# A change to a kernel

A Trainium2 kernel in Tile for eight cores. Each change is traced through the code before it is run; then its result is given, and at the end why.

## The inputs

From the reference program:

~~~python
D_MODEL = 1024
BATCH = 1
SEQ = 512
DEPTH = 1
GRID_W = 64
N_MEM = 256
HEAD_DIM = 64
MIX_WIDTH = D_MODEL
POOL_WIDTH = MIX_WIDTH // 4
POOL_WINDOWS = (2, 4, 8, 16)
POOL_GROUP = POOL_WIDTH // len(POOL_WINDOWS)
MLSTM_WIDTH = MIX_WIDTH // 4
MLSTM_HEADS = MLSTM_WIDTH // HEAD_DIM
MLSTM_CHUNK = 128
MLSTM_CONV = 5
ATTN_Q_WIDTH = MIX_WIDTH // 2
ATTN_Q_HEADS = ATTN_Q_WIDTH // HEAD_DIM
ATTN_KV_HEADS = ATTN_Q_HEADS // 4
ATTN_KV_WIDTH = ATTN_KV_HEADS * HEAD_DIM
Q_BLOCK = 128
ROPE_THETA = 10000.0
IN_SPLITS = (POOL_WIDTH, MLSTM_WIDTH, MLSTM_WIDTH, MLSTM_WIDTH, MLSTM_WIDTH,
             2 * MLSTM_HEADS, 2 * MLSTM_HEADS, ATTN_Q_WIDTH, ATTN_KV_WIDTH, ATTN_KV_WIDTH)
IN_COLS = sum(IN_SPLITS)
CA_HEADS = 4
CA_WIDTH = D_MODEL // 2
CA_HEAD_DIM = CA_WIDTH // CA_HEADS
N_EXPERTS = 16
EC_CAPACITY_FACTOR = 2
D_FF_EXPERT = 2 * D_MODEL
EPS = 1e-6
kernel_name = 'hybrid_pool_mlstm_gqa_ec_encoder'
F32 = jnp.float32
_drawn_inputs = setup_float32
def setup_float32(seed: int = 0) -> dict:
    key = jax.random.key(0)
    ks = jax.random.split(key, 24)
    nrm = lambda k, shape, scale: jax.random.normal(k, shape, F32) * scale
    gain = lambda k, shape: 1.0 + 0.05 * jax.random.normal(k, shape, F32)
    gate_b = jnp.concatenate([nrm(ks[7], (DEPTH, 2 * MLSTM_HEADS), 0.1),
                              3.0 + nrm(ks[8], (DEPTH, 2 * MLSTM_HEADS), 0.5)], axis=-1)
    return {
        'x': nrm(ks[0], (BATCH, SEQ, D_MODEL), 1.0),
        'mem': nrm(ks[1], (BATCH, N_MEM, D_MODEL), 1.0),
        'norm_mix_g': gain(ks[2], (DEPTH, D_MODEL)),
        'w_in': nrm(ks[3], (DEPTH, D_MODEL, IN_COLS), D_MODEL ** -0.5),
        'pool_w': nrm(ks[4], (DEPTH, len(POOL_WINDOWS), POOL_GROUP, POOL_GROUP), POOL_GROUP ** -0.5),
        'pool_scale': gain(ks[5], (DEPTH, POOL_WIDTH)),
        'mlstm_conv_w': nrm(ks[6], (DEPTH, MLSTM_CONV, 2 * MLSTM_WIDTH), MLSTM_CONV ** -0.5),
        'mlstm_gate_b': gate_b,
        'mlstm_norm_g': gain(ks[9], (DEPTH, MLSTM_WIDTH)),
        'q_norm_g': gain(ks[10], (DEPTH, HEAD_DIM)),
        'k_norm_g': gain(ks[11], (DEPTH, HEAD_DIM)),
        'w_out': nrm(ks[12], (DEPTH, MIX_WIDTH, D_MODEL), MIX_WIDTH ** -0.5),
        'norm_mem_g': gain(ks[13], (DEPTH, D_MODEL)),
        'ca_wq': nrm(ks[14], (DEPTH, D_MODEL, CA_WIDTH), D_MODEL ** -0.5),
        'ca_wkv': nrm(ks[15], (DEPTH, D_MODEL, 2 * CA_WIDTH), D_MODEL ** -0.5),
        'ca_wo': nrm(ks[16], (DEPTH, CA_WIDTH, D_MODEL), CA_WIDTH ** -0.5),
        'norm_ffn_g': gain(ks[17], (DEPTH, D_MODEL)),
        'router_w': nrm(ks[18], (DEPTH, D_MODEL, N_EXPERTS), D_MODEL ** -0.5),
        'expert_w_gu': nrm(ks[19], (DEPTH, N_EXPERTS, D_MODEL, 2 * D_FF_EXPERT), D_MODEL ** -0.5),
        'expert_w_down': nrm(ks[20], (DEPTH, N_EXPERTS, D_FF_EXPERT, D_MODEL), D_FF_EXPERT ** -0.5),
        'final_norm_g': gain(ks[21], (D_MODEL,)),
    }
def setup_float32(seed=0):
    import zlib
    import numpy as np
    out = dict(_drawn_inputs(seed))
    spreads = {}
    factors = {'mlstm_norm_g': 3.432,
     'q_norm_g': 8.0,
     'k_norm_g': 8.0,
     'norm_mem_g': 5.399,
     'norm_ffn_g': 3.335}
    for name, (base, spread) in spreads.items():
        noise = np.random.default_rng([zlib.crc32(name.encode()), seed]).standard_normal(out[name].shape)
        drawn = base * np.exp(spread * noise) if base else spread * noise
        out[name] = jnp.asarray(drawn.astype(out[name].dtype))
    for name, factor in factors.items():
        out[name] = (out[name] * factor).astype(out[name].dtype)
    return out
def setup_inputs():
    return {k: jnp.asarray(v).astype(jnp.bfloat16) for k, v in setup_float32(0).items()}
~~~

## The kernel

This version passes the check below. Parts that the changes do not touch are left out, as marked.

~~~python
import math
import numpy as np
import ml_dtypes
import concourse.bass as bass
from concourse import mybir
AF = mybir.ActivationFunctionType
ALU = mybir.AluOpType
BF = mybir.dt.bfloat16
F32 = mybir.dt.float32
X = mybir.AxisListType.X
EPS = 1e-6
G8 = [list(range(8))]
NB1 = 5
NB2 = 9
NB3 = 3
def input_shard_spec():
    ax = ("core_a", "core_b", "hbm")
    return {
        "expert_w_gu": (None, ax, None, None),
        "expert_w_down": (None, ax, None, None),
    }
def _tables():
    t = np.arange(512)
    rows, cols = t // 64, t % 64
    inv = 10000.0 ** (-np.arange(16) / 16.0)
    ang = np.concatenate([rows[:, None] * inv, cols[:, None] * inv], axis=-1)
    p = np.arange(128)
    f = (p % 64) // 2
    cos = np.cos(ang)[:, f].T.astype(np.float32)
    sin = np.sin(ang)[:, f].T.astype(np.float32)
    rot = np.zeros((128, 128), np.float32)
    for i in range(64):
        rot[2 * i + 1, 2 * i] = -1.0
        rot[2 * i, 2 * i + 1] = 1.0
    blk = np.zeros((128, 128), np.float32)
    blk[:64, :64] = 1
    blk[64:, 64:] = 1
    tri = (p[:, None] < p[None, :]).astype(np.float32)
    tin = (p[:, None] <= p[None, :]).astype(np.float32)
    consts = np.concatenate([np.eye(128, dtype=np.float32), rot, blk, tri, tin, tin.T], axis=1).astype(ml_dtypes.bfloat16)
    rt = (f < 16)[:, None]
    rope = np.concatenate([cos[:, ::64] * rt, cos[:, :64] * ~rt, sin[:, ::64] * rt, sin[:, :64] * ~rt], axis=1).astype(np.float32)
    pc = np.zeros((8, 128, 8), np.float32)
    icnt = np.zeros((8, 64, 256), np.float32)
    for r in range(8):
        g, half = r % 4, r // 4
        w = (2, 4, 8, 16)[g]
        pc[r, :, 0] = 256.0 * half
        pc[r, :, 1 + g] = 1.0
        tt = np.arange(256) + 256 * half
        lo = np.clip(tt - w // 2, 0, 512)
        hi = np.clip(tt + w // 2, 0, 512)
        icnt[r] = (1.0 / (hi - lo))[None, :]
    return consts, rope, pc, icnt
def kernel(tc, ins, outs):
    nc = tc.nc
    v, s, g, te = nc.vector, nc.scalar, nc.gpsimd, nc.tensor
    consts_np, rope_np, pc_np, icnt_np = _tables()
    consts_d = nc.inline_tensor(consts_np)
    rope_d = nc.inline_tensor(rope_np)
    pc_d = nc.inline_tensor(pc_np)
    icnt_d = nc.inline_tensor(icnt_np)
    pid = nc.partition_id()
    hh = pid % 4
    half = pid // 4
    x_d = ins["x"][0]
    w_in = ins["w_in"][0]
    from contextlib import ExitStack
    with ExitStack() as es:
        keep = es.enter_context(tc.sbuf_pool(name="keep", bufs=1))
        kwx = es.enter_context(ExitStack())
        kw = kwx.enter_context(tc.sbuf_pool(name="kw", bufs=1, side="right"))
        wp1 = es.enter_context(tc.sbuf_pool(name="wp1", bufs=1))
        pp = es.enter_context(tc.psum_pool(name="pp", bufs=1))
        def ps1(name, shape=(128, 512), dt=F32):
            return pp.tile(list(shape), dt, name=name, tag="p1", bufs=5)
        def ps3(name, shape=(128, 512), dt=F32):
            return pp.tile(list(shape), dt, name=name, tag="p3", bufs=3)
        ph1 = es.enter_context(ExitStack())
        ee = ph1.enter_context(tc.sbuf_pool(name="ee", bufs=1))
        e1 = ph1.enter_context(tc.sbuf_pool(name="e1", bufs=1))
        s.preload_act_table_set("natural_log_exp_and_others")
        xs_ = ee.tile([128, 4, 1024], BF, name="x_tok")
        cstb = keep.tile([128, 768], BF, name="cstb")
        s.dma_start(out=cstb[:, 0:128], in_=consts_d[:, 0:128])
        for i in range(2):
            (nc.sync, s)[i].dma_start(out=xs_[:, 2 * i:2 * i + 2, :], in_=x_d[i * 256:(i + 1) * 256, :].rearrange("(a p) d -> p a d", p=128))
        g8 = e1.tile([8, 128], BF, name="g8")
        s.dma_start(out=g8[:], in_=ins["norm_mix_g"][0].rearrange("(k p) -> k p", p=128))
        s.dma_start(out=cstb[:, 128:768], in_=consts_d[:, 128:768])
        identb = cstb[:, 0:128]
        trib = cstb[:, 384:512]
        def seg(dst, col):
            nc.sync.dma_start(out=dst, in_=w_in[:, col].rearrange("(k p) c -> p k c", p=128))
        def ds(a, n):
            return bass.ds(a, n)
        WC = ee.tile([128, 8, 3, 128], BF, name="WC")
        WV = ee.tile([128, 8, 144], BF, name="WV")
        seg(WC[:, :, 1, 0:64], ds(hh * 64 + 256, 64))
        seg(WC[:, :, 1, 64:128], ds(hh * 64 + 512, 64))
        seg(WV[:, :, 64:128], ds(hh * 64 + 768, 64))
        seg(WV[:, :, 128:144], slice(1280, 1296))
        seg(WV[:, :, 0:64], ds(half * 64 + 1936, 64))
        seg(WC[:, :, 0, 0:64], ds(pid * 64 + 1296, 64))
        seg(WC[:, :, 0, 64:128], ds(half * 64 + 1808, 64))
        seg(WC[:, :, 2, 64:128], ds(hh * 64 + 0, 64))
        seg(WC[:, :, 2, 0:64], ds(hh * 64 + 1024, 64))
        rope = e1.tile([128, 1024], F32, name="rope")
        ropec = e1.tile([128, 2, 72], F32, name="ropec")
        nc.sync.dma_start(out=ropec[:], in_=rope_d[:, :].rearrange("p (a b) -> p a b", a=2))
        pct = e1.tile([128, 8], F32, name="pct")
        g.dma_start(out=pct[:], in_=pc_d[ds(pid, 1), :, :].rearrange("o p c -> p (o c)"))
        icnt = e1.tile([128, 256], F32, name="icnt")
        g.dma_start(out=icnt[64:128, :], in_=icnt_d[ds(pid, 1), :, :].rearrange("o p c -> p (o c)"))
        g24 = e1.tile([24, 128], BF, name="g24")
        small_b = e1.tile([128, 16], BF, name="small_b")
        v.memset(small_b[:], 0.0)
        qn = ins["q_norm_g"][0].rearrange("(p o) -> p o", o=1)
        kn = ins["k_norm_g"][0].rearrange("(p o) -> p o", o=1)
        g.dma_start(out=small_b[0:64, 0:1], in_=qn)
        g.dma_start(out=small_b[64:128, 0:1], in_=kn)
        cw = ins["mlstm_conv_w"][0]
        g.dma_start(out=small_b[0:64, 1:6], in_=cw[:, ds(hh * 64, 64)].rearrange("k c -> c k"))
        g.dma_start(out=small_b[64:128, 1:6], in_=cw[:, ds(hh * 64 + 256, 64)].rearrange("k c -> c k"))
        mgb = e1.tile([128, 64], BF, name="mgb")
        g.dma_start(out=mgb[:], in_=ins["mlstm_norm_g"][0:1, ds(hh * 64, 64)].to_broadcast([128, 64]))
        g.dma_start(out=small_b[64:128, 6:7], in_=ins["pool_scale"][0][ds(hh * 64, 64)].rearrange("(p o) -> p o", o=1))
        for i, src in enumerate((ins["norm_mem_g"][0], ins["norm_ffn_g"][0], ins["final_norm_g"])):
            g.dma_start(out=g24[8 * i:8 * i + 8, :], in_=src.rearrange("(k p) -> k p", p=128))
        gb_b = e1.tile([128, 16], BF, name="gb_b")
        g.dma_start(out=gb_b[:], in_=ins["mlstm_gate_b"][0:1, :].to_broadcast([128, 16]))
        pw_b = e1.tile([128, 64], BF, name="pw_b")
        g.dma_start(out=pw_b[64:128, :], in_=ins["pool_w"][0][ds(hh, 1), :, :].rearrange("o c e -> c (o e)"))
        memb = e1.tile([128, 1024], BF, name="memb")
        nc.sync.dma_start(out=memb[:], in_=ins["mem"][0][ds(half * 128, 128), :])
        wkv = e1.tile([128, 8, 2, 128], BF, name="wkv")
        for i in range(2):
            nc.sync.dma_start(out=wkv[:, :, i, :], in_=ins["ca_wkv"][0][:, ds(hh * 128 + 512 * i, 128)].rearrange("(k p) c -> p k c", p=128))
        xo = e1.tile([64, 1024], BF, name="xo")
        nc.sync.dma_start(out=xo[:], in_=x_d[ds(pid * 64, 64), :])
        WA = kw.tile([128, 4, 1024], BF, name="WA")
        WB = kw.tile([128, 4, 1024], BF, name="WB")
        wo_d = ins["w_out"][0]
        nc.sync.dma_start(out=WB[0:64], in_=wo_d[256:512, :].rearrange("(h p) n -> p h n", p=64))
        nc.sync.dma_start(out=WB[64:128], in_=wo_d[0:256, :].rearrange("(h p) n -> p h n", p=64))
        nc.sync.dma_start(out=WA[:], in_=wo_d[512:1024, :].rearrange("(q j) n -> q j n", j=4))
        WQ = kw.tile([128, 8, 512], BF, name="WQ")
        nc.sync.dma_start(out=WQ[:], in_=ins["ca_wq"][0].rearrange("(k p) c -> p k c", p=128))
        rw_b = keep.tile([128, 8, 16], BF, name="rw_b")
        g.dma_start(out=rw_b[:], in_=ins["router_w"][0].rearrange("(k p) e -> p k e", p=128))
        gu_d, wd_d = ins["expert_w_gu"][0], ins["expert_w_down"][0]
        chunks = {}
        order = []
        for e in range(2):
            for q in range(4):
                order.append(("g", e, q))
                order.append(("u", e, q))
        for q in range(4):
            for e in range(2):
                order.append(("d", e, q))
        prev = []
        nld = [0]
        wp2 = [None, None]
        def more(n=1):
            for _ in range(n):
                i = nld[0]
                if i >= len(order):
                    return
                nld[0] += 1
                kind, e, q = order[i]
                if NB1 + NB2 <= i < NB1 + NB2 + NB3:
                    pool, tag, nb = wp2[1], "w3", NB3
                elif i < NB1 or NB1 + NB2 + NB3 <= i < 2 * NB1 + NB2 + NB3:
                    pool, tag, nb = wp1, "w1", NB1
                else:
                    pool, tag, nb = wp2[0], "w2", NB2
                if kind == "d":
                    t = pool.tile([128, 16, 256], BF, name=f"w_{kind}{e}{q}", tag=tag, bufs=nb)
                    src = wd_d[e][:, q * 256:(q + 1) * 256].rearrange("(c p) n -> p c n", p=128)
                else:
                    t = pool.tile([128, 8, 512], BF, name=f"w_{kind}{e}{q}", tag=tag, bufs=nb)
                    off = q * 512 + (2048 if kind == "u" else 0)
                    src = gu_d[e][:, off:off + 512].rearrange("(k p) f -> p k f", p=128)
                nh = t.shape[1] // 2
                for z in range(2):
                    ins_ = nc.sync.dma_start(out=t[:, z * nh:(z + 1) * nh, :], in_=src[:, z * nh:(z + 1) * nh, :])
                    if len(prev) >= 3:
                        tc.add_manual_dep(ins_.ins, prev[-3].ins.name, mybir.DependencyInfo(mybir.DependencyClass.Sync, mybir.DependencyReason.DATA), reason="throttle")
                    prev.append(ins_)
                chunks[order[i]] = t
        more(NB1)
        identf_t = keep.tile([128, 128], F32, name="identf")
        cst = e1.tile([128, 512], F32, name="cst")
        g.tensor_copy(identf_t[:], cstb[:, 0:128])
        g.tensor_copy(cst[:, 0:256], cstb[:, 128:384])
        g.tensor_copy(cst[:, 256:512], cstb[:, 512:768])
        identf = identf_t[:]
        rotm = cst[:, 0:128]
        blk = cst[:, 128:256]
        tinf = cst[:, 256:384]
        tinb = cst[:, 384:512]
        onesf = keep.tile([128, 128], F32, name="onesf")
        v.memset(onesf[:], 1.0)
        onesb = keep.tile([128, 128], BF, name="onesb")
        v.memset(onesb[:], 1.0)
        epst = keep.tile([128, 1], F32, name="epst")
        v.memset(epst[:], EPS)
        wsrc = e1.tile([128, 512], BF, name="wsrc", tag="P", bufs=4)
# ... lines 209 to 212 left out
        gains = keep.tile([128, 4, 8], F32, name="gains")
# ... lines 214 to 216 left out
        small = e1.tile([128, 16], F32, name="small")
        iota64 = keep.tile([128, 64], F32, name="iota64")
        YA = e1.tile([64, 8, 2, 64], BF, name="YA")
        YB = e1.tile([128, 8, 2, 64], BF, name="YB")
        ssq = e1.tile([128, 4], F32, name="ssq")
        xh = ee.tile([128, 8, 512], BF, name="xh")
        xl = ee.tile([128, 8, 512], BF, name="xl")
        g.tensor_copy(small[:], small_b[:])
        g.tensor_single_scalar(small[0:64, 0:1], small[0:64, 0:1], 0.125, ALU.mult)
        qk = e1.tile([128, 516], F32, name="qk")
        g.memset(qk[:, 0:2], 0.0)
        g.memset(qk[:, 514:516], 0.0)
        gbf = e1.tile([128, 16], F32, name="gbf")
        g.tensor_copy(gbf[:], gb_b[:])
        pwf = e1.tile([128, 64], F32, name="pwf")
        g.tensor_copy(pwf[64:128, :], pw_b[64:128, :])
        uo = e1.tile([128, 272], F32, name="uo")
        g.memset(uo[64:128, :], 0.0)
        Gp = e1.tile([128, 4, 2, 32], F32, name="Gp")
        g.memset(Gp[:], 0.0)
        zc = e1.tile([64, 1], F32, name="zc")
        g.memset(zc[:], 0.0)
        mhalf = keep.tile([128, 1], F32, name="mhalf")
        g.memset(mhalf[:], -0.5)
        tiny = keep.tile([128, 1], F32, name="tiny")
        g.memset(tiny[:], 1e-36)
        selt = e1.tile([64, 2, 128], BF, name="selt")
# ... lines 244 to 246 left out
        selc = e1.tile([64, 2], BF, name="selc")
# ... lines 248 to 250 left out
        mkd = e1.tile([128, 2, 2, 256], BF, name="mkd")
# ... lines 252 to 258 left out
        vh = e1.tile([128, 4, 64], BF, name="vh")
        vl = e1.tile([128, 4, 64], BF, name="vl")
        mv = e1.tile([128, 4, 65], F32, name="mv")
# ... lines 262 to 266 left out
        nidb = keep.tile([128, 128], BF, name="nidb")
# ... lines 268 to 273 left out
        ET = mybir.EngineType
        ms1.enter_context(tc.manual_schedule(engines={nc.tensor.engine, nc.vector.engine, nc.scalar.engine}))
        def s5(name, dt=F32):
            return e1.tile([128, 512], dt, name=name, tag="s512", bufs=9)
        def square(i):
            scr = ee.tile([128, 1024], BF, name="sqscr", tag="sqs")
            s.activation(scr[:], xs_[:, i, :], AF.Square, accum_out=ssq[:, i:i + 1])
        square(0)
        square(1)
        for k in range(8):
            pt = (ps1 if k < 5 else ps3)(f"xT{k}", (128, 512), BF)
            for i in range(4):
                te.transpose(pt[:, i * 128:(i + 1) * 128], xs_[:, i, k * 128:(k + 1) * 128], identb)
# ... lines 287 to 290 left out
        def proj(c, p=None, part=(0, 1)):
            p = p or ps1(f"proj{c}")
            for z in part:
                for k in range(8):
                    te.matmul(p[:], lhsT=WC[:, k, c, :], rhs=(xh, xl)[z][:, k, :], start=(z == 0 and k == 0), stop=(z == 1 and k == 7))
            return p
        p2 = proj(1)
        rcol = e1.tile([128, 4], F32, name="rcol")
        s.activation(rcol[:], ssq[:], AF.Ln, bias=epst[:], scale=1.0 / 1024)
        s.activation(rcol[:], rcol[:], AF.Exp, scale=-0.5)
        m64 = e1.tile([128, 4], BF, name="m64")
# ... lines 302 to 305 left out
        rb = e1.tile([128, 512], F32, name="rb")
# ... lines 307 to 313 left out
        vall = e1.tile([128, 4, 144], F32, name="vall")
# ... lines 315 to 320 left out
        def vsc(z):
            v.tensor_tensor(vall[:, 2 * z:2 * z + 2, :], pvs[z][:, :, 0:144], rcol[:, 2 * z:2 * z + 2].unsqueeze(2).to_broadcast([128, 2, 144]), ALU.mult)
# ... lines 323 to 330 left out
        G16 = e1.tile([128, 4, 16], F32, name="G16")
        v.tensor_tensor(G16[:], vall[:, :, 128:144], gbf[:].unsqueeze(1).to_broadcast([128, 4, 16]), ALU.add)
        Gs4 = e1.tile([128, 4, 4], F32, name="Gs4")
        v.tensor_copy(Gs4[:].unsqueeze(3), G16[:].rearrange("p i (a b) -> p i a b", b=4)[:, :, :, ds(hh, 1)])
        ab = e1.tile([128, 4, 2], F32, name="ab")
# ... lines 336 to 339 left out
        lf = e1.tile([128, 2, 4], F32, name="lf")
        v.scalar_tensor_tensor(lf[:].rearrange("p d i -> p i d"), Gs4[:, :, 2:4], 0.0, ab[:], ALU.min, ALU.subtract)
        lfs = e1.tile([128, 2, 5], F32, name="lfs")
# ... lines 343 to 351 left out
        MK = e1.tile([128, 512], BF, name="MK")
        MQ = e1.tile([128, 256], BF, name="MQ")
        MQL = e1.tile([128, 256], BF, name="MQL")
# ... lines 355 to 377 left out
        KVs = e1.tile([128, 2, 128], F32, name="KVs")
# ... lines 379 to 381 left out
        Mr = e1.tile([64, 512], F32, name="Mr", tag="s512", bufs=9)
        v.tensor_tensor_scan(Mr[0:32, :], zc[0:32, 0:1].to_broadcast([32, 512]), pg[0:32, :], 0.0, ALU.max, ALU.max)
        v.tensor_tensor_scan(Mr[32:64, ::-1], zc[32:64, 0:1].to_broadcast([32, 512]), pg[32:64, ::-1], 0.0, ALU.max, ALU.max)
        MOb = e1.tile([64, 256], BF, name="MOb")
        v.tensor_copy(MOb[:], Mr[0:64, ds(half * 256, 256)])
        Fo = e1.tile([128, 2, 2], F32, name="Fo")
        v.tensor_copy(Fo[:], pF[:, :, ds(half2, 2)].rearrange("p d i -> p i d"))
        Gg = e1.tile([128, 3, 2], F32, name="Gg")
# ... lines 390 to 402 left out
        memT = e1.tile([128, 8, 128], BF, name="memT", tag="s512", bufs=9)
# ... lines 404 to 411 left out
        QQ = e1.tile([128, 512], BF, name="QQ")
        KK = e1.tile([128, 512], BF, name="KK")
        QL = e1.tile([128, 512], BF, name="QL")
# ... lines 415 to 435 left out
        argt = [e1.tile([128, 2, 256], F32, name=f"arg{d}") for d in range(3)]
        def exparg(d):
            for j in range(2):
                s.activation(argt[d][:, j, :], pA[d][:, j, :], AF.Exp, bias=Gg[:, d, j:j + 1])
        nmx = [e1.tile([128, 1], F32, name=f"nmx{i}") for i in range(4)]
        rsm = [e1.tile([128, 1], F32, name=f"rsm{i}") for i in range(4)]
        Ps_ = [None] * 4
        def score(i):
            sc = ps3(f"sc{i}")
            te.matmul(sc[:], lhsT=QQ[:, i * 128:(i + 1) * 128], rhs=KK[:], start=True, stop=False)
            te.matmul(sc[:], lhsT=QL[64:128, i * 128:(i + 1) * 128], rhs=KK[64:128, :], start=False, stop=True)
            return sc
        def softm(i, sc):
            v.tensor_reduce(nmx[i][:], sc[:], X, ALU.max, negate=True)
            P = e1.tile([128, 512], BF, name=f"P{i}", tag="P", bufs=4)
            s.activation(P[:], sc[:], AF.Exp, bias=nmx[i][:], accum_out=rsm[i][:])
            Ps_[i] = P
        def psc_(i):
            v.reciprocal(rsm[i][:], rsm[i][:])
            v.tensor_single_scalar(Ps_[i][:], Ps_[i][:], rsm[i][:], ALU.mult)
        def amul(d):
            v.tensor_tensor(argt[d][:], argt[d][:], pSs[d // 2][:], ALU.mult)
# ... lines 458 to 474 left out
        def pvm(d, blocks, j0, dsl, first=False, last=False):
            for n, (qb, jj) in enumerate(blocks):
                te.matmul(pO[:, qb, dsl, :], lhsT=argt[d][:, jj, qb * 128:(qb + 1) * 128], rhs=mv[:, ds(j0 + jj, 1), :].rearrange("p o c -> p (o c)"),
                          start=(first and n == 0), stop=(last and n == len(blocks) - 1))
# ... lines 479 to 486 left out
        fm = e1.tile([128, 2, 2], F32, name="fm")
# ... lines 488 to 490 left out
        PP = e1.tile([128, 4, 272], F32, name="PP")
        pl = e1.tile([128, 256], F32, name="pl")
# ... lines 493 to 498 left out
        PT = e1.tile([128, 4, 512], BF, name="PT")
        pkv = ps1("pkv", (128, 2, 128))
        pav = ps1("pav", (64, 512))
        def ptr(i):
            ptp = ps3(f"ptp{i}", (128, 4, 128), BF)
            for j in range(4):
                te.transpose(ptp[:, j, :], Ps_[i][:, j * 128:(j + 1) * 128], identb)
            (s.copy if i % 2 == 0 else v.tensor_copy)(PT[:, :, i * 128:(i + 1) * 128], ptp[:])
        def pvi(i):
            n = 0
            for VV in (vh, vl):
                for j in range(4):
                    te.matmul(pav[:, i * 128:(i + 1) * 128], lhsT=VV[:, j, :], rhs=PT[:, j, i * 128:(i + 1) * 128], start=(n == 0), stop=(n == 7))
                    n += 1
# ... lines 513 to 515 left out
        rd = e1.tile([128, 2, 2], F32, name="rd")
# ... lines 517 to 519 left out
        hs = e1.tile([128, 2, 2, 64], F32, name="hs")
        v.tensor_tensor(hs[:], pO[:, :, :, 0:64], rd[:].unsqueeze(3).to_broadcast([128, 2, 2, 64]), ALU.mult)
        hsum = e1.tile([128, 2, 64], F32, name="hsum")
        v.tensor_tensor(hsum[:], hs[:, :, 0, :], hs[:, :, 1, :], ALU.add)
        ptr(1)
        hsq = e1.tile([128, 2, 64], F32, name="hsq")
        hss = e1.tile([128, 2], F32, name="hss")
# ... lines 527 to 536 left out
        gate = e1.tile([128, 2, 64], F32, name="gate")
# ... lines 538 to 550 left out
        yt = e1.tile([128, 2, 2, 64], BF, name="yt")
# ... lines 552 to 554 left out
        def yaw(z):
            zs = slice(4 * z, 4 * z + 4)
            pz = pav[:, z * 256:(z + 1) * 256].rearrange("p (S t) -> p S t", S=4)
            s.copy(YA[:, zs, 0, :], pz)
            v.tensor_tensor(YA[:, zs, 1, :], pz, YA[:, zs, 0, :], ALU.subtract)
# ... lines 560 to 562 left out
        ypl = e1.tile([128, 4, 64], F32, name="ypl")
# ... lines 564 to 579 left out
        KVg = keep.tile([128, 8, 2, 128], F32, name="KVg")
        RA = keep.tile([128, 4, 128], BF, name="RA")
        RB = keep.tile([128, 8, 128], BF, name="RB")
        with tc.collective(replica_groups=G8, shared_outs=[RA[:], RB[:], KVg[:]], sems=3) as cc:
            ib = cc.remote_dma_broadcast_einops(RB[:], YB[:].rearrange("p S a t -> p S (a t)"), remote_sem=cc.sems[1], rearrange="R P S F -> S P R F")
            ia = cc.remote_dma_broadcast_einops(RA[:], YA[:].rearrange("p S a t -> p S (a t)"), remote_sem=cc.sems[0], rearrange="R (p j) S x -> S (R p) j x", sizes={"j": 4})
            ik = cc.remote_dma_broadcast_einops(KVg[:].rearrange("p r a b -> p r (a b)"), KVs[:].rearrange("p a b -> p (a b)"), remote_sem=cc.sems[2], repeat="R p f -> S p R f")
            cc.wait_inc(cc.sems[1], ib, acquire=[RB[:]])
            cc.wait_inc(cc.sems[0], ia, acquire=[RA[:]])
            cc.wait_inc(cc.sems[2], ik, acquire=[KVg[:]])
        xoT = keep.tile([128, 8, 64], F32, name="xoT")
        pxo = ps1("pxo", (128, 8, 64), BF)
# ... lines 592 to 599 left out
        wp2[0] = es.enter_context(tc.sbuf_pool(name="wp2", bufs=1, reuse_waits="tile"))
        keep2 = es.enter_context(tc.sbuf_pool(name="keep2", bufs=1, reuse_waits="tile"))
        WO = keep2.tile([128, 4, 1024], BF, name="WO")
        more(3)
        nc.sync.dma_start(out=WO[:], in_=ins["ca_wo"][0].rearrange("(h p) n -> p h n", p=128))
        more(NB2 - 3)
        ph2 = es.enter_context(ExitStack())
# ... lines 607 to 609 left out
        Vh = e2.tile([128, 8, 128], BF, name="Vh")
        Vl = e2.tile([128, 8, 128], BF, name="Vl")
        g.tensor_copy(Vh[:], KVg[:, :, 1, :])
        g.tensor_tensor(Vl[:], KVg[:, :, 1, :], Vh[:], ALU.subtract)
        RBs = e2.tile([128, 4, 128], BF, name="RBs")
# ... lines 615 to 624 left out
                                      start=(first and n == 0 and m == 0), stop=(not first and n == 7 and m == 3))
                            n += 1
        def gb(i, z):
            return gains[:, i, hv[z]].unsqueeze(2).to_broadcast([128, 4, 64])
        x1T = [e2.tile([128, 4, 64], F32, name=f"x1T{z}") for z in range(2)]
        hg = [e2.tile([128, 4, 64], F32, name=f"hg{z}") for z in range(2)]
        hgh = [e2.tile([128, 4, 64], BF, name=f"hgh{z}") for z in range(2)]
        hgl = [e2.tile([128, 4, 64], BF, name=f"hgl{z}") for z in range(2)]
        sq2 = [e2.tile([128, 4, 64], BF, name=f"sq2{z}") for z in range(2)]
        for z in range(2):
            v.tensor_tensor(x1T[z][:], px1[z][:], xoT[:, hv[z], :], ALU.add)
            v.tensor_tensor(hg[z][:], x1T[z][:], gb(1, z), ALU.mult)
            s.copy(hgh[z][:], hg[z][:])
            v.tensor_tensor(hgl[z][:], hg[z][:], hgh[z][:], ALU.subtract)
        for z in range(2):
            s.activation(sq2[z][:], x1T[z][:], AF.Square)
        pq = ps1("pq", (128, 4, 64))
        n = 0
        for z, hl in ((0, hgh), (0, hgl), (1, hgh), (1, hgl)):
            for h in range(4):
                for k in range(4):
                    te.matmul(pq[:, h, :], lhsT=WQ[:, 4 * z + k, h * 128:(h + 1) * 128], rhs=hl[z][:, k, :], start=(n == 0 and h == 0 and k == 0), stop=(n == 3 and k == 3 and h == 3))
            n += 1
        kwx.close()
        wp2[1] = es.enter_context(tc.sbuf_pool(name="wp3", bufs=1, side="right", reuse_waits="tile"))
        more(NB3)
        def rstd_mm(sqs, nm):
            p = ps1(f"pst_{nm}", (64, 1))
            for k in range(8):
                te.matmul(p[:], lhsT=sqs[k // 4][:, k % 4, :], rhs=onesb[:, 0:1], start=(k == 0), stop=(k == 7))
            return p
        def rstd_act(p, nm):
            r = e2.tile([64, 1], F32, name=f"r_{nm}")
            s.activation(r[:], p[:], AF.Ln, bias=epst[0:64, :], scale=1.0 / 1024)
            s.activation(r[:], r[:], AF.Exp, scale=-0.5)
            return r
        pr2 = rstd_mm(sq2, "n2")
        cq = e2.tile([128, 4, 64], F32, name="cq")
        v.tensor_copy(cq[:, 0:2], pq[:, 0:2])
        s.copy(cq[:, 2:4], pq[:, 2:4])
        r2 = rstd_act(pr2, "n2")
        r2s = e2.tile([64, 1], F32, name="r2s")
        v.tensor_single_scalar(r2s[:], r2[:], 128 ** -0.5, ALU.mult)
        psc = [ps1(f"psc{z}", (64, 256)) for z in range(4)]
        nmc = [e2.tile([64, 1], F32, name=f"nmc{h}") for h in range(4)]
        Pc = [e2.tile([64, 256], BF, name=f"Pc{h}") for h in range(4)]
        pct_ = ps3("pcT", (128, 8, 64), BF)
        PcT = e2.tile([128, 8, 64], BF, name="PcT")
        for h in range(4):
            for mh in range(2):
                te.matmul(psc[h][:, mh * 128:(mh + 1) * 128], lhsT=cq[:, h, :], rhs=KVg[:, mh * 4 + h, 0, :], start=True, stop=True)
        for h in range(4):
            v.tensor_reduce(nmc[h][:], psc[h][:], X, ALU.max, negate=True)
            v.tensor_single_scalar(nmc[h][:], nmc[h][:], r2s[:], ALU.mult)
            s.activation(Pc[h][:], psc[h][:], AF.Exp, bias=nmc[h][:], scale=r2s[:])
            for mh in range(2):
                te.transpose(pct_[:, mh * 4 + h, :], Pc[h][:, mh * 128:(mh + 1) * 128], identb[0:64, 0:64])
        v.tensor_copy(PcT[:], pct_[:])
        pcd = ps1("pcd", (128, 4, 64))
        pco = ps1("pco", (128, 4, 64))
        for h in range(4):
            for mh in range(2):
                te.matmul(pcd[:, h, :], lhsT=onesb[:], rhs=PcT[:, mh * 4 + h, :], start=(mh == 0), stop=(mh == 1))
        rD = e2.tile([128, 4, 64], F32, name="rD")
        s.activation(rD[:], pcd[:], AF.Ln)
        s.activation(rD[:], rD[:], AF.Exp, scale=-1.0)
        for h in range(4):
            n = 0
            for VV in (Vh, Vl):
                for mh in range(2):
                    te.matmul(pco[:, h, :], lhsT=VV[:, mh * 4 + h, :], rhs=PcT[:, mh * 4 + h, :], start=(n == 0), stop=(n == 3))
                    n += 1
        oT = e2.tile([128, 4, 64], F32, name="oT")
        oh = e2.tile([128, 4, 64], BF, name="oh")
        ol = e2.tile([128, 4, 64], BF, name="ol")
        v.tensor_tensor(oT[:], pco[:], rD[:], ALU.mult)
        v.tensor_copy(oh[:], oT[:])
        v.tensor_tensor(ol[:], oT[:], oh[:], ALU.subtract)
        px2 = [ps3(f"px2{z}", (128, 4, 64)) for z in range(2)]
        x2T = keep2.tile([128, 8, 64], F32, name="x2T")
        h3 = [e2.tile([128, 4, 64], F32, name=f"h3{z}") for z in range(2)]
        sq3 = [e2.tile([128, 4, 64], BF, name=f"sq3{z}") for z in range(2)]
        h3h = [e2.tile([128, 4, 64], BF, name=f"h3h{z}") for z in range(2)]
        h3l = [e2.tile([128, 4, 64], BF, name=f"h3l{z}") for z in range(2)]
        for z in range(2):
            for hl in (oh, ol):
                for m in range(4):
                    for h in range(4):
                        te.matmul(px2[z][:, m, :], lhsT=WO[:, h, (4 * z + m) * 128:(4 * z + m + 1) * 128], rhs=hl[:, h, :],
                                  start=(hl is oh and m == 0 and h == 0), stop=(hl is ol and m == 3 and h == 3))
        for z in range(2):
            v.tensor_tensor(x2T[:, hv[z], :], px2[z][:], x1T[z][:], ALU.add)
            v.tensor_tensor(h3[z][:], x2T[:, hv[z], :], gb(2, z), ALU.mult)
            s.copy(h3h[z][:], h3[z][:])
            s.activation(sq3[z][:], x2T[:, hv[z], :], AF.Square)
            v.tensor_tensor(h3l[z][:], h3[z][:], h3h[z][:], ALU.subtract)
        plg = ps1("plg", (64, 16))
        ph3 = [ps1(f"ph3{z}", (64, 4, 128), BF) for z in range(2)]
        def rmm(z, hl, n):
            for k in range(4):
                te.matmul(plg[:], lhsT=hl[z][:, k, :], rhs=rw_b[:, 4 * z + k, :], start=(n == 0 and k == 0), stop=(n == 3 and k == 3))
        rmm(0, h3h, 0)
        rmm(0, h3l, 1)
        for k in range(4):
            te.transpose(ph3[0][:, k, :], h3h[0][:, k, :], identb)
        rmm(1, h3h, 2)
        rmm(1, h3l, 3)
        pr3 = rstd_mm(sq3, "n3")
        for k in range(4):
            te.transpose(ph3[1][:, k, :], h3h[1][:, k, :], identb)
        r3 = rstd_act(pr3, "n3")
        lmx = e2.tile([64, 1], F32, name="lmx")
        lsm = e2.tile([64, 1], F32, name="lsm")
        v.tensor_reduce(lmx[:], plg[:], X, ALU.max, negate=True)
        v.tensor_single_scalar(lmx[:], lmx[:], r3[:], ALU.mult)
        aff = e2.tile([64, 16], F32, name="aff")
        s.activation(aff[:], plg[:], AF.Exp, bias=lmx[:], scale=r3[:], accum_out=lsm[:])
        v.reciprocal(lsm[:], lsm[:])
        v.tensor_single_scalar(aff[:], aff[:], lsm[:], ALU.mult)
        H3 = e2.tile([64, 1024], BF, name="H3")
        s.activation(H3[:, 0:512], ph3[0][:].rearrange("p k d -> p (k d)"), AF.Copy, scale=r3[:])
        v.tensor_single_scalar(H3[:, 512:1024], ph3[1][:].rearrange("p k d -> p (k d)"), r3[:], ALU.mult)
        AG = keep2.tile([128, 4, 16], F32, name="AG")
        HG = keep2.tile([128, 4, 1024], BF, name="HG", tag="HG")
        with tc.collective(replica_groups=G8, shared_outs=[AG[:], HG[:]], sems=2) as cc:
            ia = cc.remote_dma_broadcast_einops(AG[:], aff[:], remote_sem=cc.sems[0], repeat="R (p j) e -> S (R p) j e", sizes={"j": 4})
            ib = cc.remote_dma_broadcast_einops(HG[:], H3[:], remote_sem=cc.sems[1], repeat="R (p j) e -> S (R p) j e", sizes={"j": 4})
            cc.wait_inc(cc.sems[0], ia, acquire=[AG[:]])
            cc.wait_inc(cc.sems[1], ib, acquire=[HG[:]])
        ac = e2.tile([128, 4, 2], F32, name="ac")
        v.tensor_copy(ac[:], AG[:, :, ds(pid * 2, 2)])
        nac = e2.tile([128, 4, 2], F32, name="nac")
        v.tensor_single_scalar(nac[:], ac[:], -1.0, ALU.mult)
        pab = [ps1(f"pab{e}") for e in range(2)]
        for e in range(2):
            for j in range(4):
                te.transpose(pab[e][:, j * 128:(j + 1) * 128], ac[:, j, e:e + 1].to_broadcast([128, 128]), identf)
        cntv = e2.tile([128, 2, 2], F32, name="cntv")
        cnts = e2.tile([128, 2, 2], F32, name="cnts")
        for e in range(2):
            for jj in range(2):
                sc0 = e2.tile([128, 512], BF, name=f"cs0{e}{jj}", tag="cs0", bufs=2)
                v.tensor_scalar(sc0[:], pab[e][:], ac[:, jj, e:e + 1], 0.0, ALU.is_gt, ALU.add, accum_out=cntv[:, e, jj:jj + 1])
                sc1 = e2.tile([128, 512], BF, name=f"cs1{e}{jj}", tag="cs1", bufs=2)
                s.activation(sc1[:], pab[e][:], AF.Sign, bias=nac[:, 2 + jj, e:e + 1], accum_out=cnts[:, e, jj:jj + 1])
        mskb = e2.tile([128, 4, 2], BF, name="mskb")
        v.tensor_single_scalar(mskb[:, 0:2, :], cntv[:].rearrange("p e j -> p j e"), 63.5, ALU.is_lt)
        v.tensor_single_scalar(mskb[:, 2:4, :], cnts[:].rearrange("p e j -> p j e"), -383.5, ALU.is_lt)
        mb = mskb[:].rearrange("p j e -> p (j e)")
        psl = ps1("psl", (128, 8))
        te.matmul(psl[:, 0:8], lhsT=trib, rhs=mb, start=True, stop=False)
        te.matmul(psl[:, 0:8], lhsT=nidb[:], rhs=mb, start=False, stop=False)
        te.matmul(psl[:, 2:8], lhsT=onesb[:], rhs=mb[:, 0:6], start=False, stop=False)
        te.matmul(psl[:, 4:8], lhsT=onesb[:], rhs=mb[:, 0:4], start=False, stop=False)
        te.matmul(psl[:, 6:8], lhsT=onesb[:], rhs=mb[:, 0:2], start=False, stop=True)
        Ps = [e2.tile([128, 4, 64], BF, name=f"Ps{z}") for z in range(2)]
        for z in range(2):
            v.tensor_tensor(Ps[z][:], iota64[:].unsqueeze(1).to_broadcast([128, 4, 64]), psl[:, 4 * z:4 * z + 4].unsqueeze(2).to_broadcast([128, 4, 64]), ALU.is_equal)
        xe = keep2.tile([128, 8, 128], BF, name="xe")
        pxs = [ps3(f"pxs{kk}", (128, 4, 128)) for kk in range(2)]
        def disp(kk, j):
            for k in range(4):
                te.matmul(pxs[kk][:, k, :], lhsT=HG[:, j, (4 * kk + k) * 128:(4 * kk + k + 1) * 128],
                          rhs=Ps[j // 2][:, 2 * (j % 2):2 * (j % 2) + 2, :].rearrange("p e s -> p (e s)"),
                          start=(j == 0 and k == 0), stop=(j == 3 and k == 3))
        for j in range(4):
            disp(0, j)
        for j in range(4):
            disp(1, j)
        v.tensor_copy(xe[:, 0:2], pxs[0][:, 0:2])
        s.copy(xe[:, 2:4], pxs[0][:, 2:4])
        v.tensor_copy(xe[:, 4:6], pxs[1][:, 0:2])
        s.copy(xe[:, 6:8], pxs[1][:, 2:4])
        Pg = e2.tile([128, 8, 64], BF, name="Pg")
        for z in range(2):
            g.tensor_tensor(Pg[:, 4 * z:4 * z + 4], Ps[z][:], ac[:, 2 * z:2 * z + 2, :].rearrange("p j e -> p (j e)").unsqueeze(2).to_broadcast([128, 4, 64]), ALU.mult)
        ms2.close()
        Gs = keep2.tile([128, 8, 16, 4], BF, name="Gs")
        def scatter_matrix():
            pgs = ps1("pgs", (128, 4, 128), BF)
            for j in range(4):
                te.transpose(pgs[:, j, :], Pg[:, 2 * j:2 * j + 2, :].rearrange("p e s -> p (e s)"), identb)
            for j in range(4):
                v.tensor_copy(Gs[:, :, :, j], pgs[:, j, :].rearrange("p (S q) -> p S q", S=8))
        scatter_matrix()
        ph2.close()
        e3 = es.enter_context(tc.sbuf_pool(name="e3", bufs=1, reuse_waits="tile"))
        act = [e3.tile([128, 16, 64], BF, name=f"act{e}") for e in range(2)]
        for e in range(2):
            for q in range(4):
                wg, wu = chunks[("g", e, q)], chunks[("u", e, q)]
                pgu = ps1(f"pgu{e}{q}", (128, 2, 4, 64))
                for z, w in ((0, wg), (1, wu)):
                    for c in range(4):
                        for k in range(8):
                            te.matmul(pgu[:, z, c, :], lhsT=w[:, k, c * 128:(c + 1) * 128], rhs=xe[:, k, e * 64:(e + 1) * 64], start=(k == 0), stop=(k == 7))
                    more()
                sl_ = e3.tile([128, 4, 64], F32, name="silu", tag="silu", bufs=2)
                s.activation(sl_[:], pgu[:, 0], AF.Silu)
                v.tensor_tensor(act[e][:, q * 4:(q + 1) * 4, :], sl_[:], pgu[:, 1], ALU.mult)
        x3g = e3.tile([128, 8, 64], F32, name="x3g")
        sq4 = e3.tile([128, 8, 64], BF, name="sq4")
        p4 = ps3("p4", (64, 1))
        pf = [ps3(f"pf{z}", (64, 4, 128)) for z in range(2)]
        Gsf = Gs[:].rearrange("p S q j -> p S (q j)")
        RPs = {}
        def down(q):
            py = ps1(f"py{q}", (128, 256))
            for c in range(16):
                for e in range(2):
                    te.matmul(py[e * 64:(e + 1) * 64, :], lhsT=act[e][:, c, :], rhs=chunks[("d", e, q)][:, c, :],
                              start=(c == 0), stop=(c == 15), tile_position=(0, e * 64))
            more(2)
            ysb = e3.tile([128, 256], BF, name=f"ysb{q}", tag="ysb", bufs=2)
            v.tensor_copy(ysb[:], py[:])
            PO = e3.tile([128, 8, 2, 64], BF, name=f"PO{q}", tag="PO", bufs=2)
            for z in range(2):
                pc_ = ps1(f"pc{q}{z}", (128, 8, 64))
                te.matmul(pc_[:], lhsT=ysb[:, z * 128:(z + 1) * 128], rhs=Gsf, start=True, stop=True)
                (v.tensor_copy if z == 0 else s.copy)(PO[:, :, z, :], pc_[:])
            RP = e3.tile([128, 8, 128], BF, name=f"RP{q}")
            with tc.collective(replica_groups=G8, shared_outs=[RP[:]], sems=1) as cc:
                inc = cc.remote_dma_broadcast_einops(RP[:], PO[:].rearrange("p S m t -> p S (m t)"), remote_sem=cc.sems[0], rearrange="R P S F -> S P R F")
                cc.wait_inc(cc.sems[0], inc, acquire=[RP[:]])
            RPs[q] = RP
        def combine(q):
            pm = ps1(f"pm{q}", (128, 2, 64))
            for r in range(8):
                te.matmul(pm[:].rearrange("p a b -> p (a b)"), lhsT=identb, rhs=RPs[q][:, r, :], start=(r == 0), stop=(r == 7))
            sl2 = slice(2 * q, 2 * q + 2)
            x3 = e3.tile([128, 2, 64], F32, name=f"x3{q}", tag="x3", bufs=2)
            v.tensor_tensor(x3[:], pm[:], x2T[:, sl2, :], ALU.add)
            s.activation(sq4[:, sl2, :], x3[:], AF.Square)
            v.tensor_tensor(x3g[:, sl2, :], x3[:], gains[:, 3, sl2].unsqueeze(2).to_broadcast([128, 2, 64]), ALU.mult)
            for k in range(2 * q, 2 * q + 2):
                te.matmul(p4[:], lhsT=sq4[:, k, :], rhs=onesb[:, 0:1], start=(k == 0), stop=(k == 7))
            for k in range(2 * q, 2 * q + 2):
                te.transpose(pf[k // 4][:, k % 4, :], x3g[:, k, :], identf)
        down(0)
        down(1)
        combine(0)
        down(2)
        combine(1)
        down(3)
        combine(2)
        combine(3)
        r4 = e3.tile([64, 1], F32, name="r4")
        v.tensor_scalar(r4[:], p4[:], 1.0 / 1024, EPS, ALU.mult, ALU.add)
        g.tensor_tensor(r4[:], r4[:], mhalf[0:64, :], ALU.pow)
        FO = e3.tile([64, 1024], BF, name="FO")
        s.activation(FO[:, 0:512], pf[0][:].rearrange("p k d -> p (k d)"), AF.Copy, scale=r4[:])
        v.tensor_single_scalar(FO[:, 512:1024], pf[1][:].rearrange("p k d -> p (k d)"), r4[:], ALU.mult)
        FG = keep2.tile([128, 4, 1024], BF, name="FG", tag="HG")
        with tc.collective(replica_groups=G8, shared_outs=[FG[:]], sems=1) as cc:
            inc = cc.remote_dma_broadcast_einops(FG[:], FO[:], remote_sem=cc.sems[0], repeat="R (p j) e -> S (R p) j e", sizes={"j": 4})
            cc.wait_inc(cc.sems[0], inc, acquire=[FG[:]])
        nc.sync.dma_start(out=outs[0][0].rearrange("(q j) d -> q j d", j=4), in_=FG[:])
~~~

## The check

Each version is built for the chip and then run in the instruction-level simulator with its race detector on. The run must end, and the outputs must be finite and agree with the reference within bounds. A version can fail by a data race, a semaphore race, a deadlock, NaN or inf, wrong values, a read of memory that it has not written, or a refusal by the build. The simulator fills memory that was never written with NaN and refuses most reads of bytes that still belong to an earlier tile. Tile gives a tile its slot at its first write; tiles of one tag take their slots in the order in which the code first writes them, while other ready work may be reordered; a deadlock over slots is found when the kernel is built.

## Change 1, to the kernel above

~~~diff
--- before.py
+++ after.py
@@ -3,6 +3,7 @@
 import ml_dtypes
 import concourse.bass as bass
 from concourse import mybir
+from concourse.replica_groups import get_cc_xor_peer_info
 AF = mybir.ActivationFunctionType
 ALU = mybir.AluOpType
 BF = mybir.dt.bfloat16
@@ -822,6 +823,8 @@
                 sl_ = e3.tile([128, 4, 64], F32, name="silu", tag="silu", bufs=2)
                 s.activation(sl_[:], pgu[:, 0], AF.Silu)
                 v.tensor_tensor(act[e][:, q * 4:(q + 1) * 4, :], sl_[:], pgu[:, 1], ALU.mult)
+        FG = keep2.tile([128, 4, 1024], BF, name="FG", tag="HG")
+        g.memset(FG[:], 0.0)
         x3g = e3.tile([128, 8, 64], F32, name="x3g")
         sq4 = e3.tile([128, 8, 64], BF, name="sq4")
         p4 = ps3("p4", (64, 1))
@@ -830,8 +833,8 @@
         RPs = {}
         def down(q):
             py = ps1(f"py{q}", (128, 256))
-            for c in range(16):
-                for e in range(2):
+            for e in range(2):
+                for c in range(16):
                     te.matmul(py[e * 64:(e + 1) * 64, :], lhsT=act[e][:, c, :], rhs=chunks[("d", e, q)][:, c, :],
                               start=(c == 0), stop=(c == 15), tile_position=(0, e * 64))
             more(2)
@@ -874,8 +877,18 @@
         FO = e3.tile([64, 1024], BF, name="FO")
         s.activation(FO[:, 0:512], pf[0][:].rearrange("p k d -> p (k d)"), AF.Copy, scale=r4[:])
         v.tensor_single_scalar(FO[:, 512:1024], pf[1][:].rearrange("p k d -> p (k d)"), r4[:], ALU.mult)
-        FG = keep2.tile([128, 4, 1024], BF, name="FG", tag="HG")
         with tc.collective(replica_groups=G8, shared_outs=[FG[:]], sems=1) as cc:
-            inc = cc.remote_dma_broadcast_einops(FG[:], FO[:], remote_sem=cc.sems[0], repeat="R (p j) e -> S (R p) j e", sizes={"j": 4})
-            cc.wait_inc(cc.sems[0], inc, acquire=[FG[:]])
-        nc.sync.dma_start(out=outs[0][0].rearrange("(q j) d -> q j d", j=4), in_=FG[:])
+            for arm in tc.SwitchCoreId([mybir.EngineType.Pool], n=128):
+                r = arm.logical % 8
+                if r:
+                    to = get_cc_xor_peer_info(arm.logical, r)
+                    cc.remote_dma(FG[64 * (r % 2):64 * (r % 2) + 64, r // 2, :], FO[:], remote_sem=cc.sems[0], pid=to.peer_pid,
+                                  routing_id=to.peer_routing_id, dma_engine_mask=to.peer_dma_mask)
+                else:
+                    cc.wait_entry_barrier(synchronizes=[FG[:]])
+                    total = sum(get_cc_xor_peer_info(arm.logical + q, q).peer_dma_mask.bit_count() for q in range(1, 8))
+                    cc.wait_inc(cc.sems[0], total, acquire=[FG[:]])
+        out4 = outs[0][0].rearrange("(a b p) d -> b p a d", a=4, b=2)
+        nc.sync.dma_start(out=out4[0, :, 0, :], in_=FO[:])
+        s.dma_start(out=out4[1], in_=FG[64:128])
+        nc.sync.dma_start(out=out4[0, :, 1:4, :], in_=FG[0:64, 1:4, :])
~~~

### Trace

1. Hunks in order.
- Import of `get_cc_xor_peer_info`, a build-time helper.
- `FG` moves from after `FO` to before `x3g`. Same pool `keep2`, same tag "HG", same shape. A Pool `memset` to 0.0 is added.
- `down(q)`: the loops over `c` and `e` swap. This touches one "p1" bank, `py`.
- The last collective: the broadcast from every core to every core becomes seven point-to-point sends inside `tc.SwitchCoreId`, with one semaphore `cc.sems[0]`.
- The store: one DMA from `FG` becomes three, from `FO`, `FG[64:128]` and `FG[0:64, 1:4, :]`.

2. `FG` in tag "HG". `HG` and `FG` are both [128, 4, 1024] bf16, 8192 bytes per partition, so the slot does not grow. The memset is now the first write of `FG`, and the slot passes to it when the last reader of `HG` is done. Those readers are the `disp(kk, j)` matmuls, for j = 0..3 and kk = 0, 1, all written earlier. They wait on nothing that comes after the memset. `keep2` is entered on `es` and remains open when `ph2.close()` runs. No cycle arises over this slot.

3. Is the memset legal? `g.memset(FG[:], 0.0)` is GpSimd on SBUF, which the Trainium skill's GPSIMD page lists as a common operation. PSUM is not touched. Its Pool compute neighbours are the `Pg` multiplies before it and the `r4` pow much later. The memset shares no bytes with either.

4. The `down` loop. Does `start` of the second half clear the first half's bits? For e=0, c=0..15 writes `py[0:64, :]`: start at c=0, stop at c=15. Then e=1 writes `py[64:128, :]` in the same way. The output is 256 fp32 columns in one bank. The Trainium skill's PSUM page gives the region cleared on trn2 as the bank times the 32-partition quadrants written. So e=0 clears quadrants 0 and 1, and e=1 clears quadrants 2 and 3. The finished sums of e=0 keep both data and bits. Both positions, (0, 0) and (0, 64), use the full rows from row 0 and differ in column tile, so the warning about different row tiles does not apply. Each half still gets 16 products in ascending c, so the arithmetic is unchanged.

5. Do the weights for the new order exist? `order` has 24 entries. Before the expert loop 5 + 9 + 3 = 17 are issued, and the loop's sixteen `more()` calls cover the remaining 7. Index 17 is d(e=1, q=0), in "w1", following chunk 0, which is g(0,0). Index 21 is the last of that w1 round and follows chunk 4; 22 and 23 go to "w2". For their slots all wait on gate and up matmuls only. No d chunk waits for another d chunk's slot, and the throttle makes a load wait only for earlier loads, so running e=0 to the end before e=1 closes no loop.

6. Which core sends to which? With `r = arm.logical % 8` and an xor peer of distance r, core 1 goes to 0, core 4 to 0, and core 7 to 0, because xor with its own low three bits clears them. Core 0 takes the else arm. All seven senders therefore target the group's first core.

7. Destination bytes. r=1: `FG[64:128, 0, :]`. r=2: `FG[0:64, 1, :]`. r=4: `FG[0:64, 2, :]`. r=7: `FG[64:128, 3, :]`. Each takes `FO[:]`, [64, 1024] bf16, so shapes agree. The seven regions are disjoint. The one block left unsent is `FG[0:64, 0, :]`, belonging to r=0.

8. Is the semaphore total right? The receiver sums `get_cc_xor_peer_info(arm.logical + q, q).peer_dma_mask.bit_count()` for q = 1..7. For arm.logical = 0 the q=3 term is the call with (3, 3), which is exactly the sender's `to` on core 3. The same mask is used as `dma_engine_mask`. One increment per masked engine gives agreement term by term. The Trainium skill does not say how `remote_dma` counts, but its DMA page describes each participating engine's last descriptor as a +1. The wait needs the full sum, so no subset of senders meets it. On cores 1..7 nobody increments and nobody waits.

9. Can a send land before core 0's memset? The memset is traced before the collective, and `shared_outs=[FG[:]]` declares `FG`. The else arm has `cc.wait_entry_barrier(synchronizes=[FG[:]])`; the sending arms print no such call. The old broadcast printed none either, but that alone does not settle `remote_dma`. The declaration of `FG` as a shared output is what must make each core's ready signal follow its earlier accesses. The inside of the builder is not printed, so some risk remains here.

10. Does a sender overwrite `FO` while its DMA reads? After the sends `FO` is only read, by `nc.sync.dma_start(out=out4[0, :, 0, :], in_=FO[:])`. Two reads do not conflict, and nothing writes `FO` later.

11. The stores. `"(a b p) d -> b p a d"` with a=4, b=2 gives p=64 and row a·128 + b·64 + p. Core r owns rows 64r, per `x_d[ds(pid * 64, 64), :]`, so r = 2a + b. `out4[0, :, 0, :]` is rows 0..63 from core 0's `FO`: right. `out4[1]` is [64, 4, 1024] from `FG[64:128]`, whose index a holds r = 2a + 1: right. `out4[0, :, 1:4, :]` from `FG[0:64, 1:4, :]` holds r = 2, 4, 6: right. The three destinations are disjoint and cover 512 rows. The issuing queues are SP and ACT, without cast. On core 0 the two `FG` reads follow `acquire=[FG[:]]`.

12. What do cores 1..7 store? Their `FG` holds only zeros from the memset, so the reads are of written bytes and finite. Their `FO` goes to rows 0..63 of their own `outs[0]`. Core 3, for instance, stores its tokens 192..255 there and zeros elsewhere. That differs from the reference on those cores. Formerly every core stored the full result. The printed code names no output sharding, only `input_shard_spec`, so whether the comparison takes one core's copy or all eight is not shown. The zero fill points to a design in which only the first core's copy counts, but this is not closed by a line.

13. Weighing. Slot, PSUM, index and count checks hold on core 0. Two items lean on unseen behaviour: the copies on cores 1..7 (wrong values if they are compared, on every schedule) and the senders' entry barrier (a data race if absent). The first would rank above the second as certain. The riskiest new access is the remote write into core 0's `FG`, covered by `shared_outs=[FG[:]]` and read only after `cc.wait_inc(cc.sems[0], total, acquire=[FG[:]])`. The forecast is a pass, with wrong values as the main alternative.

Verdict before the run: it passes the check (chance of passing: 66 in 100).

### Result

The version passed the check.

## Why change 1 passed

A near version read memory that it had not written, or went out of bounds:

~~~text
concourse.bass_interp.WorkerFailure: Worker process crashed during simulation: 2 (exit code 1), 3 (exit code 1), 4 (exit code 1), 5 (exit code 1), 6 (exit code 1), 7 (exit code 1), 8 (exit code 1)
Worker 2 raised RuntimeError: Attempt to read data for sbuf tensor FG_2316 (id: 239) accessed memory that's potentially conflicting with
- HG_1373 (line 749, id: 183)
(The other workers' errors are in this exception's `raised`, and on stderr.)
~~~

From that version to this one:

~~~diff
--- before.py
+++ after.py
@@ -824,4 +824,6 @@
                 s.activation(sl_[:], pgu[:, 0], AF.Silu)
                 v.tensor_tensor(act[e][:, q * 4:(q + 1) * 4, :], sl_[:], pgu[:, 1], ALU.mult)
+        FG = keep2.tile([128, 4, 1024], BF, name="FG", tag="HG")
+        g.memset(FG[:], 0.0)
         x3g = e3.tile([128, 8, 64], F32, name="x3g")
         sq4 = e3.tile([128, 8, 64], BF, name="sq4")
@@ -876,5 +878,4 @@
         s.activation(FO[:, 0:512], pf[0][:].rearrange("p k d -> p (k d)"), AF.Copy, scale=r4[:])
         v.tensor_single_scalar(FO[:, 512:1024], pf[1][:].rearrange("p k d -> p (k d)"), r4[:], ALU.mult)
-        FG = keep2.tile([128, 4, 1024], BF, name="FG", tag="HG")
         with tc.collective(replica_groups=G8, shared_outs=[FG[:]], sems=1) as cc:
             for arm in tc.SwitchCoreId([mybir.EngineType.Pool], n=128):
~~~

The easiest place to break is the final store on cores 1 to 7. Each of them sends its `FO` to the group's first core and receives nothing, yet `s.dma_start(out=out4[1], in_=FG[64:128])` and the `FG[0:64, 1:4, :]` store run on every core. `FG` has tag "HG" in a `bufs=1` pool, so it takes over the bytes of `HG`. The rule, from the task's check and the message, is that a tile owns its bytes only once it has been written.

The near version made `FG` just before the collective, with no local write. The message names `FG_2316` in conflict with `HG_1373`. Workers 2 to 8 crashed, seven of them, and worker 1 is absent. That matches seven senders, while the core that received has its remote writes. Matching worker numbers to cores is likely but not printed.

`g.memset(FG[:], 0.0)` writes all of `FG` on every core, after the `disp` matmuls have read `HG`, so those stores read owned, finite zeros. The block core 0 never receives, `FG[0:64, 0, :]`, is not read; its rows come from `FO`. The pass shows that the other cores' zeros did not fail the comparison; that only core 0's copy counts is likely.

The trace in hindsight. Step 12 decided it: on cores 1 to 7 "the reads are of written bytes", because of the memset.

Step 8 is false in "nobody increments and nobody waits". The sending arms announce 0 on that slot, but the join pads them up to the largest arm's count, and the `FG` stores stand after the join and wait for it.

Step 13 names the remote write into core 0 as the riskiest access; the near version failed at the local reads instead.

The recounts hold: 24 chunks, 17 loaded before the expert loop, 7 left for 16 calls, 8192 bytes.

Steps 8 and 9 rest partly on unseen builder code. The pass settles, for the simulator, the doubt on the entry barrier and the doubt on the other cores' outputs; on a chip, not run.

To carry over. When an all-to-all broadcast becomes sends to one core, check each core that no longer receives: if it still reads the destination tile, and that tile reuses another's slot, find a local write to those bytes first.
